# A change to a kernel

A Trainium2 kernel in raw Bass. Each change is traced through the code before it is run; then its result is given, and at the end why.

## The inputs

From the reference program:

~~~python
D_MODEL = 1024
BATCH = 1
SEQ = 512
DEPTH = 2
N_A_LAYERS = DEPTH // 2
N_B_LAYERS = DEPTH - N_A_LAYERS
EPS = 1e-5
N_MOD = 9
D_FF = 2816
FFN_HALF = 0.5
SSM_EXPAND = 2
D_INNER = SSM_EXPAND * D_MODEL
SSM_HEADDIM = 64
SSM_HEADS = D_INNER // SSM_HEADDIM
SSM_GROUPS = 8
SSM_STATE = 128
CONV_WIDTH = 4
CHUNK = 128
CONV_DIM = D_INNER + 2 * SSM_GROUPS * SSM_STATE
IN_PROJ_DIM = D_INNER + CONV_DIM + SSM_HEADS
ATT_HEADS = 16
KV_HEADS = 4
HEAD_DIM = 64
WINDOW = 128
kernel_name = "yoco_mamba2_swa_sink_macaron_adaln"
_drawn_inputs = setup_inputs
def setup_inputs(seed: int = 0) -> dict:
    key = jax.random.key(seed)
    ks = jax.random.split(key, 32)
    f32 = jnp.float32
    nrm = lambda k, shape, s: jax.random.normal(k, shape, f32) * s
    D = D_MODEL
    dt0 = jnp.exp(jax.random.uniform(ks[10], (N_A_LAYERS, SSM_HEADS), f32,
                                     np.log(1e-3), np.log(1e-1)))
    dt_bias = dt0 + jnp.log(-jnp.expm1(-dt0))
    return {
        "x": nrm(ks[0], (BATCH, SEQ, D), 1.0),
        "c": nrm(ks[1], (BATCH, D), 1.0),
        "ffn_norm_w": 1.0 + nrm(ks[2], (DEPTH, 2, D), 0.02),
        "ffn_w_gu": nrm(ks[3], (DEPTH, 2, D, 2 * D_FF), D ** -0.5),
        "ffn_w_down": nrm(ks[4], (DEPTH, 2, D_FF, D), D_FF ** -0.5),
        "mod_w": nrm(ks[5], (DEPTH, D, N_MOD * D), 0.5 * D ** -0.5),
        "mod_b": nrm(ks[6], (DEPTH, N_MOD * D), 0.02),
        "mix_norm_w": 1.0 + nrm(ks[7], (DEPTH, D), 0.02),
        "ssm_w_in": nrm(ks[8], (N_A_LAYERS, D, IN_PROJ_DIM), D ** -0.5),
        "ssm_conv_w": nrm(ks[9], (N_A_LAYERS, CONV_WIDTH, CONV_DIM), CONV_WIDTH ** -0.5),
        "ssm_conv_b": nrm(ks[11], (N_A_LAYERS, CONV_DIM), 0.02),
        "ssm_dt_bias": dt_bias,
        "ssm_a_log": jnp.log(jax.random.uniform(ks[12], (N_A_LAYERS, SSM_HEADS), f32, 1.0, 16.0)),
        "ssm_d": 1.0 + nrm(ks[13], (N_A_LAYERS, SSM_HEADS), 0.1),
        "ssm_norm_w": 1.0 + nrm(ks[14], (N_A_LAYERS, D_INNER), 0.02),
        "ssm_w_out": nrm(ks[15], (N_A_LAYERS, D_INNER, D), D_INNER ** -0.5),
        "kv_norm_w": 1.0 + nrm(ks[16], (D,), 0.02),
        "kv_mod_w": nrm(ks[17], (D, 2 * D), 0.5 * D ** -0.5),
        "kv_mod_b": nrm(ks[18], (2 * D,), 0.02),
        "w_kv": nrm(ks[19], (D, 2 * KV_HEADS * HEAD_DIM), D ** -0.5),
        "b_kv": nrm(ks[20], (2 * KV_HEADS * HEAD_DIM,), 0.02),
        "attn_w_q": nrm(ks[21], (N_B_LAYERS, D, ATT_HEADS * HEAD_DIM), D ** -0.5),
        "attn_b_q": nrm(ks[22], (N_B_LAYERS, ATT_HEADS * HEAD_DIM), 0.02),
        "attn_sinks": nrm(ks[23], (N_B_LAYERS, ATT_HEADS), 0.5),
        "attn_w_o": nrm(ks[24], (N_B_LAYERS, ATT_HEADS * HEAD_DIM, D), (ATT_HEADS * HEAD_DIM) ** -0.5),
        "attn_b_o": nrm(ks[25], (N_B_LAYERS, D), 0.02),
        "final_norm_w": 1.0 + nrm(ks[26], (D,), 0.02),
    }
def setup_inputs(seed=0):
    import zlib
    import numpy as np
    out = dict(_drawn_inputs(seed))
    spreads = {}
    factors = {'ffn_norm_w': 8.0,
     'mix_norm_w': 6.58,
     'ssm_conv_b': 21.217,
     'ssm_d': 200.0,
     'ssm_norm_w': 26.613,
     'kv_norm_w': 21.356,
     'kv_mod_b': 8.0,
     'b_kv': 64.0,
     'attn_b_q': 8.0,
     'attn_sinks': 200.0,
     'attn_b_o': 64.0,
     'final_norm_w': 23.397}
    for name, (base, spread) in spreads.items():
        noise = np.random.default_rng([zlib.crc32(name.encode()), seed]).standard_normal(out[name].shape)
        drawn = base * np.exp(spread * noise) if base else spread * noise
        out[name] = __import__('jax').numpy.asarray(drawn.astype(out[name].dtype))
    for name, factor in factors.items():
        out[name] = (out[name] * factor).astype(out[name].dtype)
    return out
~~~

## The kernel

This version passes the check below. Parts that the changes do not touch are left out, as marked.

~~~python
from contextlib import ExitStack
import concourse.bass as bass
from concourse import mybir
F32 = mybir.dt.float32
F32R = mybir.dt.float32r
ALU = mybir.AluOpType
ACT = mybir.ActivationFunctionType
AX = mybir.AxisListType
P = 128
D = 1024
T = 512
DT = D // P
# ... lines 13 to 21 left out
ONE = 1
SLAB = 8 * P
# ... lines 24 to 42 left out
 M_SH1B, M_SC1B, M_G1B, M_SHMB, M_SCMB, M_GMB, M_SH2B, M_SC2B, M_G2B) = range(20)
NMOD = 20
# ... lines 45 to 61 left out
def trunk(nc, w_stream, w_mod, w_first, w_dt, x_in, c_in, c_32_in, cols_in, ssm_cols_in, ssm_rows_in, att_rows_in, out):
    ctx = ExitStack()
    with ctx:
        def sem(name):
            return ctx.enter_context(nc.semaphore(name))
        def sb(stack, name, shape, dt=F32):
            return stack.enter_context(nc.sbuf_tensor(name, shape, dt))
        ones = sb(ctx, "ones", [P, P])
# ... lines 70 to 72 left out
        mod = sb(ctx, "mod", [P, NMOD, DT])
# ... lines 74 to 83 left out
        tmp = sb(ctx, "tmp", [P, 2, T])
        sumsq = sb(ctx, "sumsq", [P, T])
# ... lines 86 to 113 left out
                after = sb(r, "after", [P, P])
# ... lines 115 to 148 left out
        bank = [ctx.enter_context(nc.psum_tensor(f"bank{i}", [P, T], F32)) for i in range(8)]
# ... lines 150 to 161 left out
        mod_step, mod_col = sem("mod_step"), sem("mod_col")
        col_step = sem("col_step")
        half_done = sem("half_done")
        ss_step, sq_ready, x_ready, stat_done, rs_step = (
            sem("ss_step"), sem("sq_ready"), sem("x_ready"), sem("stat_done"), sem("rs_step"))
# ... lines 167 to 174 left out
        def prep_hi(act, b4, l, width=SLAB):
            s = l % RING
            act.wait_ge(raw_loaded[s], 16 * (b4 + l // RING) + 16)
            act.wait_ge(slab_used, 4 * b4 + l + 1)
            nc.scalar.activation(w_hi_sb[:, s, 0:width], raw[:, s, 0:width], ACT.Copy).then_inc(w_hi, 1)
        def prep_lo(dve, b4, l, width=SLAB):
            s = l % RING
            dve.wait_ge(w_hi, 4 * b4 + l + 1)
            nc.vector.tensor_tensor(w_lo_sb[:, s, 0:width], raw[:, s, 0:width], w_hi_sb[:, s, 0:width],
                                    ALU.subtract).then_inc(w_lo, 1)
# ... lines 185 to 197 left out
            mm.then_inc(slab_used, 1)
        half = (slice(0, T // 2), slice(T // 2, T))
        h_before = (0, 8, 24, 40, 56, 64, 80)
        PAIR = 5
# ... lines 202 to 208 stand in the diff
            return 4 * st - 2 if st else 0
        def use_pair_half(pe, b4, l, banks, m_hi, m_lo, hf, ready=None, stat=None):
            for k in range(8):
                if k == 6 and stat is not None:
# ... lines 213 to 237 left out
        def mod_block(dve, v, j, first=False):
# ... lines 239 to 244 left out
            to = mod[:, bass.ds(v, 1), j:j + 1].rearrange("p v j -> p (v j)")
            nc.vector.scalar_tensor_tensor(w, w, 1.0, c_row[:, :], ALU.mult, ALU.mult, accum_out=to).then_inc(mod_step, 1)
        def mod_collect(dve, v):
            dve.wait_ge(mod_step, 8 * v + 8)
            b = cols[:, COLS["modb"][0]:COLS["modb"][1]].rearrange("p (v j) -> p v j", j=DT)
            nc.vector.tensor_tensor(mod[:, v, :], mod[:, v, :], b[:, v, :], ALU.add).then_inc(mod_col, 1)
# ... lines 251 to 254 left out
        def square(act, st, j):
            act.wait_ge(x_ready, x_before(st) + j + 1)
            nc.scalar.activation(tmp[:, 0, :], x[:, j, :], ACT.Square).then_inc(sq_ready, 1)
        def square_half(act, st, hf):
            act.wait_ge(x_ready, x_before(st) + last_half(st, hf))
            nc.scalar.activation(tmp[:, 0, half[hf]], x[:, DT - 1, half[hf]], ACT.Square).then_inc(sq_ready, 1)
        def pair_square_half(act, hf):
            act.wait_ge(x_ready, x_before(PAIR) + 7 + 2 * hf)
            nc.scalar.activation(c_row[:, half[hf]], x[:, DT - 2, half[hf]], ACT.Square).then_inc(sq_ready, 1)
        def clear_sum(dve):
            nc.vector.memset(sumsq[:, :], 0.0)
            nc.vector.memset(tmp[:, 0, :], 0.0).then_inc(ss_step, 1)
        def add_square(dve, st, j):
            dve.wait_ge(sq_ready, ONE + x_before(st) + j)
            dve.wait_ge(ss_step, ss_before(st) + j + 1)
            nc.vector.tensor_tensor(sumsq[:, :], sumsq[:, :], tmp[:, 0, :], ALU.add).then_inc(ss_step, 1)
        def stat_tensor(pe, st, hf):
            pe.wait_ge(ss_step, ss_before(st + 1))
# ... lines 273 to 275 left out
            pe.wait_ge(sq_ready, ONE + x_before(st) + last_half(st, hf))
# ... lines 277 to 280 left out
        def rstd_scalar(act, st, hf=None):
# ... lines 282 to 287 left out
        def columns_vector(dve, count, sc, w):
            nc.vector.scalar_tensor_tensor(scale_col[:, :], mod[:, sc, :], 1.0, w, ALU.add, ALU.mult).then_inc(col_step, 1)
            dve.wait_ge(col_step, count)
# ... lines 291 to 294 left out
        def norm_vector(dve, st, hs, sh, hi, lo, hf=None, between=None):
# ... lines 296 to 298 left out
            def rest(j):
                dve.wait_ge(h_hi_ready, h0 + j + 1)
                nc.vector.scalar_tensor_tensor(lo[:, j, at], norm_tile(j, hf), mod[:, sh, j:j + 1], hi[:, j, at],
                                               ALU.add, ALU.subtract).then_inc(h_lo_ready, 1)
# ... lines 303 to 313 left out
        def norm_scalar(act, hs, sh, hi, hf=None, between=None):
            at = slice(0, T) if hf is None else half[hf]
            h0 = h_before[hs] + 8 * (hf or 0)
            for j in range(DT):
                act.wait_ge(t_ready, h0 + j + 1)
                nc.scalar.activation(hi[:, j, at], norm_tile(j, hf), ACT.Identity, bias=mod[:, sh, j:j + 1],
# ... lines 320 to 322 left out
        def first_norm_vector(dve):
# ... lines 324 to 327 left out
            def collect(g):
# ... lines 329 to 336 left out
                for v in (M_SH1A, M_SC1A):
                    made_in = bank[6 + g % 2][:, 0:2] if g and v == M_SH1A else mod[:, v, two]
                    op = nc.vector.tensor_tensor(mod[:, v, two], made_in, b[:, v, two], ALU.add)
# ... lines 340 to 343 left out
                    elif v == M_SC1A:
                        op.then_inc(first_step, 1)
                        dve.wait_ge(first_step, 1)
                    elif 2 * g + 2 == DT:
                        op.then_inc(mod_col, MOD_FIRST)
                op = nc.vector.scalar_tensor_tensor(scale_col[:, two], mod[:, M_SC1A, two], 1.0,
                                                    cols[:, w + 2 * g:w + 2 * g + 2], ALU.add, ALU.mult)
# ... lines 351 to 361 left out
            def rest(j):
                dve.wait_ge(h_hi_ready, j + 1)
                nc.vector.scalar_tensor_tensor(h_lo[:, j, :], norm_tile(j, None), mod[:, M_SH1A, j:j + 1], h_hi[:, j, :],
                                               ALU.add, ALU.subtract).then_inc(h_lo_ready, 1)
# ... lines 366 to 370 left out
            for b in range(DT // 2):
                if b:
                    sum_of(M_SC1A, 2 * b)
                    sum_of(M_SC1A, 2 * b + 1)
# ... lines 375 to 398 stand in the diff
            norm_scalar(act, hs, sh, hi, 1)
        def turn_over_vector(dve, st, hs, sh, hi, lo, n1, gate, late=False):
            def between(j):
                if j == 2 and late:
                    prep_lo(dve, n1 // 4, 1)
                if j == 2 and st == PAIR:
                    dve.wait_ge(slab_used, RING + n1 - 1)
                    pair_update_half(dve, 1)
                if j == 4:
                    dve.wait_ge(slab_used, RING + n1)
                    update_half(dve, bank[7], gate, 1)
            norm_vector(dve, st, hs, sh, hi, lo, 0, between)
            prep_lo(dve, n1 // 4, 2)
            prep_lo(dve, n1 // 4, 3)
            norm_vector(dve, st, hs, sh, hi, lo, 1)
        def pair_update_half(dve, hf):
            j = DT - 2
            nc.vector.scalar_tensor_tensor(x[:, j, half[hf]], bank[4][:, half[hf]], mod[:, M_GMB, j:j + 1],
                                           x[:, j, half[hf]], ALU.mult, ALU.add).then_inc(x_ready, 1)
        def update_half(dve, ps, gate, hf):
            nc.vector.scalar_tensor_tensor(x[:, DT - 1, half[hf]], ps[:, half[hf]], gate, x[:, DT - 1, half[hf]],
                                           ALU.mult, ALU.add).then_inc(x_ready, 1)
        def widths(l, spj):
            return 6 * P if spj == DOWN_SPJ and l % spj == spj - 1 else SLAB
        def last_tile_tensor(pe, n, spj, ps, m_hi, m_lo, ktiles, st, stat_after):
            for hf in range(2):
# ... lines 425 to 436 left out
                if hf == 0:
                    mm.then_inc(half_done, 1)
        def project_tensor(pe, n0, ktiles, spj, m_hi, m_lo, ready, st, stat_after):
            for j in range(DT - 1):
                if spj == 1 and j > 1:
                    pe.wait_ge(x_ready, x_before(st) + j - 1)
# ... lines 443 to 445 left out
            if spj == 1:
                pe.wait_ge(x_ready, x_before(st) + DT - 2)
            last_tile_tensor(pe, n0 + spj * (DT - 1), spj, (bank[5], bank[7]), m_hi, m_lo, ktiles, st, stat_after)
        def log_tables():
            nc.scalar.preload_act_table_set("natural_log")
        def silu_tables():
            nc.scalar.preload_act_table_set("silu_and_others")
        def project_scalar(act, n0, spj, st, last=False):
            log_tables()
            for j in range(DT):
                for s in range(spj):
                    l = j * spj + s + 2
                    if last and l >= DT * spj:
                        continue
                    if j < DT - 1 or l < spj * j + RING:
                        prep_hi(act, n0 // 4, l, widths(l, spj))
                if j < DT - 1:
                    square(act, st, j)
                else:
                    square_half(act, st, 0)
        def project_vector(dve, n0, spj, gate, st, last=False, mod0=None):
            clear_sum(dve)
            for j in range(DT):
                v = None if mod0 is None else mod0 + j // 2
                at = 5 * (j % 2)
                for s in range(spj):
# ... lines 472 to 474 left out
                    if last and l >= DT * spj:
                        continue
                    if j < DT - 1 or l < spj * j + RING:
                        prep_lo(dve, n0 // 4, l, widths(l, spj))
# ... lines 479 to 483 left out
                add_square(dve, st, j)
                if j < DT - 1:
                    dve.wait_ge(slab_used, RING + n0 + (j + 1) * spj)
                    nc.vector.scalar_tensor_tensor(x[:, j, :], bank[4 + j % 2][:, :], gate(j), x[:, j, :],
                                                   ALU.mult, ALU.add).then_inc(x_ready, 1)
                else:
                    dve.wait_ge(half_done, st)
                    update_half(dve, bank[5], gate(j), 0)
            if mod0 is not None:
                dve.wait_ge(mod_col, mod0 + MOD_DOWN)
        def ffn_turns(eng, mod0, turn, halved):
# ... lines 495 to 500 left out
            elif halved:
# ... lines 502 to 505 left out
            else:
                with eng.Fori(0, MOD_GU) as v:
                    for part in range(2):
                        turn(2 * v + part, mod0 + v, part)
# ... lines 510 to 518 stand in the diff
                w = slice(k * P, (k + 1) * P)
                for l in range(2 * u, 2 * u + 2):
                    if k == 0:
                        pe.wait_ge(w_lo, l + 1)
                    mm = product3(bank[l][:, :], w_hi_sb[:, l, w], w_lo_sb[:, l, w], h_hi[:, k, :], h_lo[:, k, :],
                                  k == 0, k == 7)
                    if k == 7:
                        mm.then_inc(slab_used, 1)
            def shift_rows(b):
                pe.wait_ge(first_loaded[2 * b], 16)
                if b == 1:
                    pe.wait_ge(c_32_ready, 1)
                if b == 3:
                    pe.wait_ge(rows_copied, 1)
                w = first_mod[:, 2 * b:2 * b + 2, :].rearrange("p j d -> p (j d)")
                for k in range(DT):
                    g = slice(32 * (k % 4), 32 * (k % 4) + 32)
                    mm = nc.tensor.matmul(bank[4 + b % 2][g, 0:2 * P], c_32[:, k, :], w[:, k * 2 * P:(k + 1) * 2 * P],
                                          start=k < 4, stop=k >= 4)
                mm.then_inc(rows_made, 1)
            def shift_columns(b):
                pe.wait_ge(rows_copied, b)
                for t in range(2):
# ... lines 542 to 561 stand in the diff
                b4 = n0 // 4 + i
                ready = lambda j: pe.wait_ge(h_lo_ready, h_before[hs] + j + 1)
                if first and k == 0:
                    first_quad(pe)
                    pe.wait_ge(a_ready, ONE + 1)
                    return
                if first:
# ... lines 569 to 572 left out
                    pe.wait_ge(a_ready, ONE + FT * k + 1)
# ... lines 574 to 577 left out
            project_tensor(pe, n0 + GU_SLABS, FT, DOWN_SPJ, a_hi, a_lo,
                           lambda f: pe.wait_ge(a_lo_ready, ONE + FT * k + f + 1), st, 3)
        def ffn_scalar(act, k, n0, st, mod0=None, halved=False, last=False, between=None):
            def turn(i, v, part, first=False):
                b4 = n0 // 4 + i
                def preps(u):
                    prep_hi(act, b4, 2 * u + 2)
                    prep_hi(act, b4, 2 * u + 3)
                def leave(u):
                    f = 2 * i + u
                    act.wait_ge(slab_used, RING + 4 * b4 + 2 * u + 1)
                    act.wait_ge(a_ready, ONE + FT * k + f)
                    nc.scalar.activation(tmp[:, 0, :], bank[2 * u][:, :], ACT.Silu).then_inc(silu_done, 1)
                    act.wait_ge(a_ready, ONE + FT * k + f + 1)
                    nc.scalar.activation(a_hi[:, f, :], tmp[:, 1, :],
# ... lines 593 to 607 left out
        def ffn_vector(dve, k, n0, g, st, mod0, cols_before, halved=False, last=False, between=None):
            def turn(i, v, part, first=False):
# ... lines 610 to 619 left out
                def leave(u):
# ... lines 621 to 623 left out
                    dve.wait_ge(a_lo_ready, ONE + FT * k + f)
# ... lines 625 to 644 left out
            nc.vector.tensor_scalar(gate_col[:, :], mod[:, g, :], 0.5, None, ALU.mult).then_inc(col_step, 1)
# ... lines 646 to 699 left out
        def ssm_tensor(pe):
# ... lines 701 to 741 left out
            def group_stat(g):
                pe.wait_ge(gsum_ready, g + 1)
                nc.tensor.matmul(stat_bank(g), ones[:, :], zs[:, 0, :], start=True, stop=True).then_inc(gstat_done, 1)
            def group(g):
# ... lines 746 to 774 left out
                for c in range(NCH):
# ... lines 776 to 781 left out
                    else:
                        if c < 2:
                            pe.wait_ge(z_read, 2 * g + c + 1)
                            pe.wait_ge(y_lo_ready, ONE + 8)
# ... lines 786 to 795 left out
            for j in range(4):
                out_slab(4 + j, 8, out_bank(j), lambda f: pe.wait_ge(y_lo_ready, ONE + f + 1))
            for j in range(4, DT - 1):
                pe.wait_ge(x_ready, x_before(2) + (j - 3 if j < 6 else j - 1))
                for part in range(2):
                    out_slab(2 * j + part, 8 * part, out_bank(j))
            pe.wait_ge(x_ready, x_before(2) + DT - 2)
# ... lines 803 to 817 left out
        def conv_vector(dve, g, pp, t, ps):
            y = conv_tile(pp, t)
            dve.wait_ge(conv_init, 4 * g + t + 1)
            for back in range(1, 4):
                if back > 1:
                    dve.wait_ge(conv_step, 3 * (4 * g + t) + back - 1)
                nc.vector.scalar_tensor_tensor(y[:, back:], ps[:, 0:T - back], conv_cols(g, t, 3 - back),
                                               y[:, back:], ALU.mult, ALU.add).then_inc(conv_step, 1)
# ... lines 826 to 843 left out
        def ssm_scalar(act):
# ... lines 845 to 861 left out
            nc.scalar.activation(tmp[:, 1, 0:P], bank[6][:, 2 * P:3 * P], ACT.Copy).then_inc(rows_ready, 1)
            nc.scalar.activation(tmp[:, 1, P:2 * P], bank[6][:, 3 * P:4 * P], ACT.Exp).then_inc(rows_ready, 1)
            act.wait_ge(rows_ready, 2)
            act.dma_start(sums_rows.rearrange("c g (h l) -> (c g h) l", h=HPG), tmp[:, 1, 0:P]).then_inc(rows_stored, 16)
            act.dma_start(decay_rows.rearrange("g (n l) -> (g n) l", l=P), tmp[:, 1, P:2 * P]).then_inc(rows_stored, 16)
            def z_copy(g, t):
                act.wait_ge(slab_used, RING + S_IN + 4 + 6 * g + t + 1)
                if t == 0:
                    act.wait_ge(gstat_done, ONE + g)
# ... lines 871 to 892 left out
            def norm(g):
                act.wait_ge(gstat_done, ONE + g + 1)
# ... lines 895 to 902 left out
                elif g < last_group:
                    fall_exp(g + 1, 0)
                for t in range(2):
                    act.wait_ge(yn_ready, 2 * g + t + 1)
                    nc.scalar.activation(y_hi[:, 2 * g + t, :], tmp[:, t, :], ACT.Copy).then_inc(y_hi_ready, 1)
            def group(g):
                pp = g % 2
                first, last = g == 0, g == last_group
                l0 = 4 + 6 * g
                used = RING + S_IN + l0
                def scan(c):
                    falls(g, c)
                    fall_exp(g, c)
                def skip():
                    act.wait_ge(y_lo_ready, ONE + 2 * g)
# ... lines 918 to 921 left out
                    for t in range(2):
                        k = SSM_CONV + 2 * g + t
                        nc.scalar.activation(tmp[:, t, :], xs[:, pp, t, :], ACT.Copy,
# ... lines 925 to 927 left out
                def gated():
                    act.wait_ge(gate_ready, g + 1)
                    nc.scalar.activation(zs[:, :, :], tmp[:, :, :], ACT.Square).then_inc(gsq_ready, 1)
                if first:
                    scan(0)
                elif g == 1:
                    falls(1, 0)
                    norm(0)
# ... lines 936 to 947 stand in the diff
                    next_conv(2)
                for t in range(2):
                    act.wait_ge(z_read, 2 * g + t + 1)
                    nc.scalar.activation(zs[:, t, :], zs[:, t, :], ACT.Silu).then_inc(silu_z, 1)
                if last:
                    gated()
                    log_tables()
# ... lines 955 to 957 left out
                if first:
                    next_conv(3)
                    silu_tiles(act, g + 1, 1 - pp, range(2, 4))
                    prep_hi(act, n4, l0 + 8)
                    gated()
                    prep_hi(act, n4, l0 + 9)
                else:
                    prep_hi(act, n4, l0 + 8)
                    gated()
                    next_conv(3)
                    prep_hi(act, n4, l0 + 9)
# ... lines 969 to 971 left out
                    log_tables()
# ... lines 973 to 975 left out
            for j in range(DT):
                for l in ((6 + j,) if j < 4 else (2 * j + 2, 2 * j + 3)):
                    prep_hi(act, S_OUT // 4, l)
                if j < DT - 1:
                    square(act, 2, j)
                else:
                    square_half(act, 2, 0)
        def ssm_vector(dve):
# ... lines 984 to 992 left out
            nc.vector.tensor_scalar(from_mid[0:HDIM, :], upto[0:HDIM, :], -1.0, None, ALU.add).then_inc(from_mid_ready, 1)
            prep_lo(dve, n4, 4)
# ... lines 995 to 998 left out
            link(nc.vector.tensor_tensor(v.rearrange("p (c h) -> p c h", c=NCH),
                                         bank[5][:, 0:NCH * HEADS].rearrange("p (c h) -> p c h", c=NCH), bias, ALU.add))
# ... lines 1001 to 1037 left out
            def mix_parts(g, c):
                dve.wait_ge(turned, 4 * g + c + 1)
                xt = bank[4][:, 0:2 * P].rearrange("p (h d) -> p h d", h=HPG)
                dt = by_head(dt_tok, c, g).unsqueeze(2).broadcast_to([P, HPG, HDIM])
                nc.vector.tensor_tensor(gm_t[:, :], cb, upto[:, :], ALU.mult).then_inc(g_ready, 1)
                nc.vector.tensor_tensor(x_dt[:, :, :], xt, dt, ALU.mult)
                if c < NCH - 1:
                    dd = by_head(dd_tok, c, g).unsqueeze(2).broadcast_to([P, HPG, HDIM])
                    nc.vector.tensor_tensor(x_dec[:, :, :], xt, dd, ALU.mult)
                    nc.vector.tensor_copy(b_tok[:, :], bank[4][:, 2 * P:3 * P])
                if c:
                    d = decays[:, c - 1, :, :]
                    dve.wait_ge(decays_loaded, 16 * (g + 1))
                    nc.vector.tensor_tensor(d, d, bc[:, g % 2, 1, chunk[c]].unsqueeze(1).broadcast_to([P, HPG, P]),
                                            ALU.mult)
            def mix_decays(g, c):
                dve.wait_ge(g_ready, 4 * g + c + 1)
                dve.wait_ge(el_ready, 4 * g + c + 1)
                e = el[:, c % 2, :, :]
                nc.vector.tensor_tensor(e, e, gm_t[:, :].unsqueeze(1).broadcast_to([P, HPG, P]),
                                        ALU.mult).then_inc(mixed, 1)
            def group(g):
                pp = g % 2
                first, last = g == 0, g == last_group
                l0 = 4 + 6 * g
                def carry(c):
                    new = bank[6][:, 0:HPG * HDIM]
                    flat = state[:, :, :].rearrange("p q n -> p (q n)")
                    if c:
                        cd = cd_all[:, :].rearrange("p (g c h) -> p g c h", g=GROUPS, c=NCH)[:, g, c, :]
                        heads = flat.rearrange("p (h d) -> p h d", h=HPG)
                        dve.wait_ge(y_done, 4 * g + c + 1)
                        nc.vector.tensor_tensor(heads, heads, cd.unsqueeze(2).broadcast_to([P, HPG, HDIM]),
                                                ALU.mult).then_inc(state_step, 1)
                        dve.wait_ge(state_step, 2 * g + c)
                        dve.wait_ge(st_done, 3 * g + c + 1)
                        nc.vector.tensor_tensor(flat, flat, new, ALU.add).then_inc(state_ready, 1)
                    else:
                        dve.wait_ge(st_done, 3 * g + 1)
                        nc.vector.tensor_copy(flat, new).then_inc(state_ready, 1)
                    dve.wait_ge(state_ready, 3 * g + c + 1)
                def gather(c):
                    t = tmp[:, :, chunk[c]]
                    if c == 0:
                        dve.wait_ge(xd_ready, 2 * g + 2)
                    dve.wait_ge(y_done, 4 * g + c + 1)
                    nc.vector.tensor_tensor(t, t, y_bank(c), ALU.add).then_inc(y_step, 1)
                def next_conv(t):
                    conv_vector(dve, g + 1, 1 - pp, t, bank[t % 2])
                def gated():
                    dve.wait_ge(silu_z, 2 * g + 2)
                    dve.wait_ge(y_step, 4 * g + 4)
                    nc.vector.tensor_tensor(tmp[:, :, :], tmp[:, :, :], zs[:, :, :], ALU.mult).then_inc(gate_ready, 1)
                def add_squares():
                    dve.wait_ge(gsq_ready, g + 1)
                    nc.vector.tensor_tensor(zs[:, 0, :], zs[:, 0, :], zs[:, 1, :], ALU.add).then_inc(gsum_ready, 1)
                if g < 2:
                    mix_parts(g, 0)
                    mix_decays(g, 0)
                if g == 1:
                    norm(0)
# ... lines 1099 to 1110 stand in the diff
                gather(NCH - 1)
                gated()
                if last:
                    add_squares()
                elif first:
                    prep_lo(dve, n4, l0 + 8)
                    add_squares()
                    prep_lo(dve, n4, l0 + 9)
                    return
                else:
                    next_conv(2)
                    add_squares()
                    prep_lo(dve, n4, l0 + 8)
                    next_conv(3)
                    prep_lo(dve, n4, l0 + 9)
                    mix_parts(g + 1, 0)
                norm(g)
            def norm(g):
                dve.wait_ge(grs_step, 2 * g + 2)
                dve.wait_ge(gate_ready, g + 1)
                for t in range(2):
                    k = SSM_CONV + 16 + 2 * g + t
                    nc.vector.scalar_tensor_tensor(tmp[:, t, :], tmp[:, t, :], ssm_cols[:, k:k + 1],
                                                   rstd[:, :], ALU.mult, ALU.mult).then_inc(yn_ready, 1)
                if 0 < g < last_group:
                    mix_decays(g + 1, 0)
                for t in range(2):
                    dve.wait_ge(y_hi_ready, 2 * g + t + 1)
                    nc.vector.tensor_tensor(y_lo[:, 2 * g + t, :], tmp[:, t, :], y_hi[:, 2 * g + t, :],
# ... lines 1140 to 1142 left out
            dve.wait_ge(y_lo_ready, ONE + 16)
            clear_sum(dve)
            for j in range(DT):
                for l in ((6 + j,) if j < 4 else (2 * j + 2, 2 * j + 3)):
                    prep_lo(dve, S_OUT // 4, l)
                add_square(dve, 2, j)
                if j < DT - 1:
                    dve.wait_ge(slab_used, RING + S_OUT + (5 + j if j < 4 else 2 * j + 2))
                    nc.vector.scalar_tensor_tensor(x[:, j, :], out_bank(j), mod[:, M_GMA, j:j + 1], x[:, j, :],
                                                   ALU.mult, ALU.add).then_inc(x_ready, 1)
                else:
                    dve.wait_ge(half_done, 2)
                    update_half(dve, bank[1], mod[:, M_GMA, j:j + 1], 0)
# ... lines 1156 to 1182 left out
        def kv_vector(dve):
# ... lines 1184 to 1188 left out
            for l in range(2):
                nc.vector.tensor_tensor(v_all[:, 2 * l:2 * l + 2, :], bank[2 + l][:, :].rearrange("p (c d) -> p c d", c=2),
                                        att_rows[:, 0:KV * HDIM].unsqueeze(1).broadcast_to([P, 2, KV * HDIM]),
                                        ALU.add).then_inc(v_ready, 1)
# ... lines 1193 to 1197 left out
        early_done, early_added, late_done = sem("early_done"), sem("early_added"), sem("late_done")
        UNITS = 2 * DT
        EARLY = 6
# ... lines 1201 to 1204 left out
        def att_tensor(pe):
            n4 = S_Q // 4
            ready = lambda j: pe.wait_ge(h_lo_ready, h_before[5] + j + 1)
            def scores(u):
# ... lines 1209 to 1211 left out
                if hf == 0:
                    pe.wait_ge(q_ready, ONE + t + 1)
                if u:
                    pe.wait_ge(masked, ONE + 2 * u)
# ... lines 1216 to 1236 left out
            def values(u):
# ... lines 1238 to 1241 left out
                if hf == 0 and t < 2:
                    pe.wait_ge(q_ready, ONE + 3 + t)
                if hf == 0 and t > 1:
                    pe.wait_ge(o_lo_ready, ONE + t - 1)
# ... lines 1246 to 1257 left out
            def query_steps(t, k0, k1):
                if k0 == 0:
                    pe.wait_ge(w_lo, 4 * n4 + t + 1)
                    pe.wait_ge(q_ready, ONE + (t - 3 if t < 6 else t - 1))
# ... lines 1262 to 1267 left out
            def output_step(l, j, k, ps, start, stop):
                w = slice((j % 2 * 4 + k % 4) * P, (j % 2 * 4 + k % 4 + 1) * P)
                pe.wait_ge(o_lo_ready, ONE + k + 1)
                return product3(ps[:, :], w_hi_sb[:, l % RING, w], w_lo_sb[:, l % RING, w],
                                o_hi[:, k, :], o_lo[:, k, :], start, stop)
            def step(i):
# ... lines 1274 to 1277 left out
                if k == 0:
                    pe.wait_ge(w_lo, S_O + j // 2 + 1)
                    if j < 2:
                        pe.wait_ge(q_ready, ONE + 7 + j)
# ... lines 1282 to 1286 left out
            def late_steps(j, k0, k1):
                if k0 == 4:
                    pe.wait_ge(w_lo, S_O + EARLY // 2 + j // 2 + 1)
                    if j in (2, 3):
                        pe.wait_ge(early_added, EARLY - 3 + j)
                for k in range(k0, k1):
                    mm = output_step(EARLY // 2 + j // 2, j, k, bank[LATE[j]], k == 4, k == 7)
                if k1 == 8:
                    mm.then_inc(slab_used if j % 2 else late_done, 1)
# ... lines 1296 to 1308 left out
            for u in range(UNITS):
                turn(u)
                step(3 * u)
                if u + 3 < UNITS:
                    scores(u + 3)
                step(3 * u + 1)
# ... lines 1315 to 1323 stand in the diff
                    if hf == 0:
                        pe.wait_ge(w_lo, S_O + j + 1)
                        pe.wait_ge(x_ready, x_before(PAIR) + j - 5)
                    elif j == DT - 2:
                        pe.wait_ge(x_ready, x_before(PAIR) + 7)
                    ps = bank[(4, (5, 7)[hf])[j - (DT - 2)]][:, half[hf]]
                    for k in range(8):
# ... lines 1331 to 1334 left out
                        if hf == 1 and j == DT - 2 and k == 3:
                            stat_tensor(pe, PAIR, 0)
                    mm.then_inc(slab_used if hf else late_done if j == DT - 2 else half_done, 1)
        def att_scalar(act):
# ... lines 1339 to 1357 left out
            def output_hi(t):
                act.wait_ge(o_done, ONE + 2 * t + 2)
# ... lines 1360 to 1363 left out
            prep_hi(act, n4, 4)
            prep_hi(act, n4, 5)
# ... lines 1366 to 1369 left out
            for u in range(UNITS):
# ... lines 1371 to 1377 left out
                if u in PREP_AT:
                    prep_hi(act, n4, PREP_AT[u])
                if u < DT:
                    act.wait_ge(gb_step, 1)
                    nc.scalar.activation(x[:, u, :], x[:, u, :], ACT.Identity, bias=gb_o[:, u:u + 1]).then_inc(gb_step, 1)
# ... lines 1383 to 1397 stand in the diff
            b = COLS["b_q"][0]
            sinks = att_rows[:, KV * HDIM:]
            nc.vector.tensor_scalar(bq8[:, :], cols[:, b:b + DT], HDIM ** -0.5, None, ALU.mult).then_inc(bq_ready, 1)
            nc.vector.tensor_tensor(gb_o[:, :], mod[:, M_GMB, :], col("b_o"), ALU.mult).then_inc(gb_step, 1)
            nc.vector.tensor_scalar(less_sinks[:, :], sinks, -1.0, None, ALU.mult)
            def mask_and_max(u):
# ... lines 1404 to 1408 left out
                for ab in range(2):
                    dve.wait_ge(scored, ONE + 2 * u + ab + 1)
                    nc.vector.tensor_tensor(probs[:, u % 4, 2 * ab:2 * ab + 2, :].rearrange("p b k -> p (b k)")[:, lo:],
                                            bank[4 + ab][:, lo:], mask[:, :, :].rearrange("p b k -> p (b k)")[:, lo:],
                                            ALU.add).then_inc(masked, 1)
                dve.wait_ge(masked, ONE + 2 * u + 2)
# ... lines 1415 to 1420 left out
                nc.vector.tensor_tensor(four(2), by_tile(sinks), four(1), ALU.add).then_inc(max_step, 1)
            def normalise(u):
# ... lines 1423 to 1425 left out
                nc.vector.tensor_tensor(st[:, 4, :], st[:, 3, :], st[:, 2, :], ALU.add).then_inc(den_step, 1)
# ... lines 1427 to 1437 left out
            def add_early(j):
# ... lines 1439 to 1444 left out
                nc.vector.scalar_tensor_tensor(x[:, j, :], bank[j % 2][:, :], mod[:, M_GMB, j:j + 1], x[:, j, :],
                                               ALU.mult, ALU.add).then_inc(early_added, 1)
            prep_lo(dve, n4, 4)
            dve.wait_ge(att_consts, 6)
            mask_and_max(0)
            prep_lo(dve, n4, 5)
            mask_and_max(1)
            normalise(0)
            for u in range(UNITS):
# ... lines 1454 to 1459 left out
                if u in (9, 10, 11, 13, 14):
                    add_early((9, 10, 11, 13, 14).index(u))
                if u - 1 in PREP_AT:
                    prep_lo(dve, n4, PREP_AT[u - 1])
# ... lines 1464 to 1483 stand in the diff
                    dve.wait_ge(late_done, j // 2 + 1)
# ... lines 1485 to 1490 stand in the diff
        def _(sp):
            def load_first(m):
                sp.dma_start(first_mod[:, m, :], w_mod[m]).then_inc(first_loaded[m], 16)
            sp.dma_start(c_32[:, :, :].rearrange("p k m -> p (k m)"), c_32_in).then_inc(c_32_loaded, 16)
# ... lines 1495 to 1588 left out
        def _(pool):
            nc.gpsimd.memset(ones[:, :], 1.0).then_inc(slab_used, RING)
# ... lines 1591 to 1624 left out
        def _(act):
            act.wait_ge(c_32_loaded, 16)
            nc.scalar.activation(c_32[:, :, :], c_32[:, :, :], ACT.Silu).then_inc(c_32_ready, 1)
            for j in range(DT):
                act.wait_ge(x_loaded if j < 4 else x_rest_loaded, 16)
                nc.scalar.activation(first_sq[:, j, :], x[:, j, :], ACT.Square).then_inc(first_sq_ready, 1)
# ... lines 1631 to 1783 left out
~~~

## The check

Each version is built for the chip and then run in the instruction-level simulator with its race detector on. The run must end, and the outputs must be finite and agree with the reference within bounds. A version can fail by a data race, a semaphore race, a deadlock, NaN or inf, wrong values, a read of memory that it has not written, or a refusal by the build. The simulator fills memory that was never written with NaN and refuses most reads of bytes that still belong to an earlier tile.

## Change 1, to the kernel above

~~~diff
--- before.py
+++ after.py
@@ -202,7 +202,7 @@
         def x_before(st):
             return 9 * (st - 1) + (st > PAIR)
         def ss_before(st):
-            return 9 * (st - 1) - (st > PAIR)
+            return 9 * (st - 1) - 2 * (st > PAIR)
         def last_half(st, hf):
             return 8 + hf * (2 if st == PAIR else 1)
         def rs_before(st):
@@ -375,24 +375,30 @@
                     collect(b)
                 scaled(2 * b)
                 scaled(2 * b + 1)
-                if b < 2:
-                    prep_lo(dve, 0, 2 * b)
+                if b == 0:
+                    prep_lo(dve, 0, 0)
                 rest(2 * b)
-                if b < 2:
-                    prep_lo(dve, 0, 2 * b + 1)
+                if b == 0:
+                    prep_lo(dve, 0, 1)
                 rest(2 * b + 1)
+                if b == 1:
+                    prep_lo(dve, 0, 2)
+                    prep_lo(dve, 0, 3)
         def turn_over_scalar(act, st, hs, sh, hi, n1, late=False):
             def between(j):
                 if j == 0 and late:
                     prep_hi(act, n1 // 4, 1)
+                if j == 2 and late:
+                    prep_hi(act, n1 // 4, 2)
                 if j == 3 and st == PAIR:
                     pair_square_half(act, 1)
-                if j == 3:
-                    log_tables()
                 if j == 4:
                     square_half(act, st, 1)
-                if j in (5, 6):
-                    prep_hi(act, n1 // 4, j - 3)
+                if j == DT - 1:
+                    if not late:
+                        prep_hi(act, n1 // 4, 2)
+                    prep_hi(act, n1 // 4, 3)
+                    log_tables()
             rstd_scalar(act, st, 0)
             norm_scalar(act, hs, sh, hi, 0, between)
             rstd_scalar(act, st, 1)
@@ -510,9 +516,9 @@
                 turn(turns - 1, None, 0)
         def down_mod(mod0):
             return None if mod0 is None else mod0 + MOD_GU
-        def keep_warm(pe, count):
+        def keep_warm(pe, count, b=7):
             for _ in range(count):
-                nc.tensor.matmul(bank[7][:, 0:P], ones[:, :], ones[:, :], start=True, stop=True)
+                nc.tensor.matmul(bank[b][:, 0:P], ones[:, :], ones[:, :], start=True, stop=True)
         def first_quad(pe):
             def pair_step(u, k):
                 pe.wait_ge(h_lo_ready, k + 1)
@@ -542,20 +548,23 @@
                     mm = nc.tensor.matmul(bank[6 + b % 2][:, t:t + 1], shift_row[:, b % 2, t * P:(t + 1) * P],
                                           spare[:, 16:17], start=True, stop=True)
                 mm.then_inc(shift_turned, 1)
+            shift_rows(1)
             pair_step(0, 0)
-            shift_rows(1)
+            shift_columns(1)
             pair_step(0, 1)
-            shift_columns(1)
-            for b in range(2, DT // 2 + 1):
-                for k in (2 * b - 2, 2 * b - 1):
-                    more = b < DT // 2 and k % 2 == 0
-                    pair_step(0, k)
-                    if more:
-                        shift_rows(b)
-                    pair_step(1, k - 2)
-                    if more:
-                        shift_columns(b)
-            pair_step(1, 6)
+            keep_warm(pe, 12, 4)
+            pair_step(0, 2)
+            shift_rows(2)
+            pair_step(0, 3)
+            shift_columns(2)
+            pair_step(1, 0)
+            pair_step(1, 1)
+            shift_rows(3)
+            pair_step(1, 2)
+            shift_columns(3)
+            for k in range(4, 8):
+                pair_step(0, k)
+                pair_step(1, k - 1)
             pair_step(1, 7)
         def ffn_tensor(pe, k, n0, hs, st, mod0=None, halved=False):
             def turn(i, v, part, first=False):
@@ -936,12 +945,14 @@
                 else:
                     z_copy(g, 0)
                 skip()
+                if g == 1:
+                    scan(1)
                 for c in range(NCH):
                     if c == 1:
                         z_copy(g, 1)
                     if c > 1 and not last:
                         next_conv(c - 2)
-                    if c:
+                    if c > 1 or c and g != 1:
                         scan(c)
                     prep_hi(act, n4, l0 + c + 4)
                 if not last:
@@ -1099,12 +1110,19 @@
                 for c in range(NCH):
                     if c > 1 and not last:
                         next_conv(c - 2)
-                    if c:
+                    if c == 1 and g == 1:
+                        carry(0)
+                        mix_parts(1, 1)
+                        gather(0)
+                        mix_decays(1, 1)
+                        prep_lo(dve, n4, l0 + 4)
+                    elif c:
                         carry(c - 1)
                         gather(c - 1)
                         mix_parts(g, c)
                         mix_decays(g, c)
-                    prep_lo(dve, n4, l0 + c + 4)
+                    if c or g != 1:
+                        prep_lo(dve, n4, l0 + c + 4)
                 if first:
                     next_conv(2)
                     next_conv(3)
@@ -1315,9 +1333,9 @@
                 step(3 * u + 2)
                 values(u)
             for k0, k1 in ((4, 7), (7, 8)):
-                for j in range(4):
+                for j in range(2):
                     late_steps(j, k0, k1)
-            for j in range(4, EARLY):
+            for j in range(2, EARLY):
                 late_steps(j, 4, 8)
             for hf in range(2):
                 for j in (DT - 2, DT - 1):
@@ -1383,15 +1401,15 @@
             output_hi(DT - 1)
             log_tables()
             prep_hi(act, n4, 14)
-            for j in range(DT):
-                if j in (2, 4, 6):
-                    prep_hi(act, n4, 14 + j // 2)
-                if j < EARLY:
-                    square(act, PAIR, j)
-                elif j == EARLY:
-                    pair_square_half(act, 0)
-                else:
-                    square_half(act, PAIR, 0)
+            for j in range(EARLY):
+                act.wait_ge(x_ready, x_before(PAIR) + j + 1)
+                nc.scalar.activation(tmp[:, j % 2, :], x[:, j, :], ACT.Square).then_inc(sq_ready, 1)
+                if j == 2:
+                    prep_hi(act, n4, 15)
+            pair_square_half(act, 0)
+            square_half(act, PAIR, 0)
+            prep_hi(act, n4, 16)
+            prep_hi(act, n4, 17)
         PREP_AT = {0: 6, 2: 7, 3: 8, 4: 9, 6: 10, 8: 11, 11: 12, 14: 13}
         def att_vector(dve):
             n4 = S_Q // 4
@@ -1464,20 +1482,13 @@
             add_early(EARLY - 1)
             output_lo(DT - 1)
             prep_lo(dve, n4, 14)
-            clear_sum(dve)
+            nc.vector.memset(sumsq[:, :], 0.0).then_inc(ss_step, 1)
             dve.wait_ge(early_added, EARLY)
-            for j in range(DT):
-                if j in (2, 4, 6):
-                    prep_lo(dve, n4, 14 + j // 2)
-                if j == DT - 1:
-                    dve.wait_ge(half_done, PAIR)
-                    update_half(dve, bank[5], mod[:, M_GMB, j:j + 1], 0)
-                    break
-                add_square(dve, PAIR, j)
-                if j == EARLY:
-                    dve.wait_ge(late_done, EARLY // 2 + 1)
-                    pair_update_half(dve, 0)
-                    continue
+            def add_late_square(j):
+                dve.wait_ge(sq_ready, ONE + x_before(PAIR) + j + 1)
+                dve.wait_ge(ss_step, ss_before(PAIR) + j + 1)
+                nc.vector.tensor_tensor(sumsq[:, :], sumsq[:, :], tmp[:, j % 2, :], ALU.add).then_inc(ss_step, 1)
+            for j in range(EARLY):
                 if j % 2:
                     dve.wait_ge(slab_used, RING + S_O + EARLY // 2 + j // 2 + 1)
                 else:
@@ -1485,6 +1496,17 @@
                 late = bank[4 + j] if j < 2 else bank[j - 2]
                 nc.vector.scalar_tensor_tensor(x[:, j, :], late[:, :], mod[:, M_GMB, j:j + 1], x[:, j, :],
                                                ALU.mult, ALU.add).then_inc(x_ready, 1)
+                if j:
+                    add_late_square(j - 1)
+                if j == 2:
+                    prep_lo(dve, n4, 15)
+            dve.wait_ge(late_done, EARLY // 2 + 1)
+            pair_update_half(dve, 0)
+            add_late_square(EARLY - 1)
+            dve.wait_ge(half_done, PAIR)
+            update_half(dve, bank[5], mod[:, M_GMB, DT - 1:DT], 0)
+            prep_lo(dve, n4, 16)
+            prep_lo(dve, n4, 17)
         mods0 = MOD_FIRST
         mods1 = MOD_FIRST + MOD_FFN
         @block.sync
~~~

### Trace

1. The diff in order.
 - `ss_before`: subtracts 2 instead of 1 past PAIR; `ss_step` thresholds.
 - `first_norm_vector`: `prep_lo` of slabs 2 and 3 moves after `rest(3)`; `w_lo`.
 - `turn_over_scalar`: `prep_hi` 2 and 3 and `log_tables` move; `w_hi`.
 - `keep_warm` gains a bank argument. `first_quad` reorders `shift_rows`, `shift_columns` and `pair_step`, with 12 warm matmuls into bank 4.
 - `ssm_scalar`: for g == 1, `scan(1)` moves before the chunk loop.
 - `ssm_vector`: for g == 1, `mix_parts(1, 1)` precedes `gather(0)`, and `prep_lo` l0+4 is late; `x_dt`, `x_dec`, `b_tok`, `gm_t`, `el`.
 - `att_tensor`: only late tiles 0 and 1 are split at k = 7.
 - `att_scalar` and `att_vector`: squares alternate `tmp[:, j % 2, :]`; the tmp memset goes; preps 15 to 17 move.

2. `ss_step` count, PAIR = 5. `ss_before(5)` = 36. The sumsq memset gives 37, and `add_late_square` j = 0..5 gives 38 to 43. `ss_before(6)` = 45 - 2 = 43, which is what `stat_tensor` waits for. Stage 6's `clear_sum` brings 44, and `add_square(6, 0)` waits for 43 + 0 + 1 = 44. The counts agree.

3. `sq_ready`: `add_late_square(j)` waits `ONE + x_before(PAIR) + j + 1`, so j + 1 squares are done; each reads the slot its square wrote. Six squares plus `pair_square_half(0)` and `square_half(0)` make 8, equal to `last_half(5, 0)`. x_ready counts stay 6 + 2 + 2 = 10.

4. Can square j overwrite `tmp[:, j % 2, :]` before `add_late_square(j - 2)` read it? Square 2 waits for x_ready 3, incremented by update 2. The Vector sequence is update 0, update 1, add 0, update 2, add 1, update 3, add 2. Add 0 precedes update 2 on that queue, strict FIFO by the Trainium skill's tensor engine page. Square 5 needs update 5, behind add 3. `square_half(PAIR, 0)` overwrites slot 0 after x_ready 8, from `update_half`, behind adds 4 and 5. Closed. The removed tmp memset only fed the old j = 0 add of zeros; every new read now follows a square. Any attention-time reader of `tmp[:, 1, :]` lies in left-out lines.

5. Does the moved prep of slab 15 lock up? Scalar does `prep_hi(15)` after square 2, which needs update 2, which needs `late_done` 2 (late tile 2). `prep_hi(15)` needs slab_used RING + S_Q + 12, given by late tile 1 if S_O is S_Q + 8. Vector's `prep_lo(15)` follows add 1, which needs square 1 only. The tensor queue wants slab 15 for j = 7, hf = 0, after all late tiles. No cycle. Slabs 16 and 17 come after `update_half`, which needs `half_done` from j = 7, hf 0; nothing there needs slab 16.

6. Late tiles: `late_steps(0,4,7)`, `(1,4,7)`, `(0,7,8)`, `(1,7,8)`, then 2 to 5 whole. k1 == 8 occurs once per tile: late_done goes 1, 2, 3 for tiles 0, 2, 4, slab_used once for 1, 3, 5. Tile 2 waits `early_added` 5 and tile 3 waits 6; `add_early(5)` precedes `output_lo(7)` on Vector, which `(0,7,8)` already needs. Banks 0 to 5 by tile are unchanged.

7. `turn_over_scalar`: a late `prep_hi` 2 waits for slab n1-2 at j = 2. For three slabs a tile that slab is released by the second half of the last tile, issued on the tensor queue; the half-0 statistic it includes has already finished for `rstd_scalar(act, st, 0)`. Vector at j = 4 waits slab_used RING + n1 on its own. `prep_hi` 3 at j = 7 needs the same count; `prep_lo` 2 and 3 come after `norm_vector` half 0. The w_hi order 1, 2, 3 holds. `log_tables` only moves a table load.

8. `first_quad`. pair_step(0, k) runs k = 0, 1, 2, 3 then 4..7; pair_step(1, k) runs 0, 1, 2 then 3..6 and 7. Complete, with start at 0 and stop at 7. pair_step(1, 0) wants w_lo 3 and 4, produced after `rest(3)`; pair_step(0, 3) already needed `rest(3)`. Vector's `collect(1)` needs columns 1, issued after pair_step(0, 0) (h_lo_ready 1, from b = 0). `collect(2)` needs columns 2, before pair_step(0, 4). `collect(3)` needs columns 3, also before. No cycle.

9. Banks there: `shift_rows(1)` uses bank 5, rows 2 bank 4, rows 3 bank 5 behind rows_copied 1. The warm matmuls write `bank[4][:, 0:P]`, and rows 2 start afresh later on the same in-order queue; its reader waits for rows 2. Columns 3 rewrite bank 7, read by `collect(1)`; pair_step(0, 3) waited for h_lo_ready 4, issued after `collect(1)`. `shift_rows(1)` no longer follows an h_lo_ready wait, so an earlier reader of bank 5 would be exposed; no printed line has one in the opening, which is mostly left out.

10. SSM, g = 1. Does deferring `prep_lo` l0+4 starve the tensor queue? `z_copy` shows l0 and l0+1 are z slabs; l0+4 refills the ring place l0 frees and lies four slabs ahead. `carry(0)` and `gather(0)` need chunk 0 results. No need for l0+4 appears before them; the chunk lines are left out. Scalar's `scan(1)` before `z_copy(1, 1)` keeps el_ready's order; its waits are left out.

11. Does `mix_parts(1, 1)` overwrite `x_dt` while y of chunk 0 still reads it? Formerly `gather(0)` waited y_done 5 first. Now only `carry(0)` stands before it, with st_done 4, plus turned 6. Those cover the read if the y matmuls precede the state matmuls on the tensor queue, where the Trainium skill says matmuls complete in program order. `carry` for c > 0 waits y_done, multiplies the state, and only then waits st_done; with state first that second wait would be redundant, so y then state is indicated. The issuing lines are left out. `x_dec` and `b_tok` feed the state product and are covered by st_done.

12. PSUM and `el`: y of chunk 1 still waits on `mixed`, incremented by `mix_decays(1, 1)`, after `gather(0)`. `gm_t` is read by `mix_decays(1, 0)`, which increments `mixed`; y of chunk 0 waits on that, and the st_done 4 that `carry(0)` waits for comes after it on the tensor queue, so its rewrite is in order.

13. Weighing: the counts close and no wait cycle appears. The riskiest access is the `x_dt` write in `mix_parts(1, 1)`, closed by `dve.wait_ge(st_done, 3 * g + 1)` under the order inferred in step 11. If that inference fails and turned 6 does not cover the read either, a data race comes first. The forecast is a pass.

Verdict before the run: it passes the check (chance of passing: 73 in 100).

### Result

The version passed the check. It also gave the right result on a Trainium2 chip.

## Why change 1 passed

A near version failed with a data race:

~~~text
PsumBankConflict: PSUM bank conflict (core 0): DVE READ(bank7) and the earlier PE WRITE(bank7) both use PSUM bank 7, partitions 0-31, and nothing orders them: the earlier instruction is PE instruction #75 and engine DVE is only synchronized with PE instructions through #60.
Prior Instruction I-6186 :  PE Matmult out=[dt.float32@bank7_set:[[512, 128], [1, 128]]] in=[dt.float32@ones_set:[[128, 128], [1, 128]], dt.float32@ones_set:[[128, 128], [1, 128]]] start_tensor_calc=True stop_tensor_calc=True tile_size=(128, 128) tile_position=(0, 0) 
[cut]
~~~

From that version to this one:

~~~diff
--- before.py
+++ after.py
@@ -517,7 +517,7 @@
         def down_mod(mod0):
             return None if mod0 is None else mod0 + MOD_GU
-        def keep_warm(pe, count):
+        def keep_warm(pe, count, b=7):
             for _ in range(count):
-                nc.tensor.matmul(bank[7][:, 0:P], ones[:, :], ones[:, :], start=True, stop=True)
+                nc.tensor.matmul(bank[b][:, 0:P], ones[:, :], ones[:, :], start=True, stop=True)
         def first_quad(pe):
             def pair_step(u, k):
@@ -553,5 +553,5 @@
             shift_columns(1)
             pair_step(0, 1)
-            keep_warm(pe, 12)
+            keep_warm(pe, 12, 4)
             pair_step(0, 2)
             shift_rows(2)
~~~

The opening could most easily have broken at the twelve warm matmuls between `pair_step(0, 1)` and `pair_step(0, 2)`. `shift_columns(1)` has just written `bank[6 + b % 2]`, which is bank 7 for b = 1. `collect(1)` on the Vector engine then takes `bank[6 + g % 2][:, 0:2]`, again bank 7, as `made_in`. Between them the Tensor queue waits only for h_lo_ready 2, from b = 0. Nothing makes it wait for that read.

`keep_warm(pe, 12, 4)` puts the warm products in bank 4. The next printed opening use of bank 4 is `shift_rows(2)`, later on the same queue. The PSUM page has matmuls start and complete in program order, and `start=k < 4` begins those sums afresh.

The near version differs only in that argument and wrote bank 7. The message names a PE write of ones times ones to bank7, PE instruction #75, against a Vector read ordered only through #60. The read is likely `collect(1)`; its id is cut. No chip run of the near version is shown; the PSUM page says two engines in one bank and quadrant at once raise an error.

The later rewrite of bank 7 by `shift_columns(3)` is held by `pair_step(0, 3)`, which waits for h_lo_ready 4, issued after `collect(1)`.

The trace in hindsight. The forecast was right. Step 9 decided the warm matmuls: bank 4, then rows 2 on the same in-order queue, and h_lo_ready 4 before columns 3 rewrite bank 7. It did not ask what bank 7, the default of `keep_warm`, would have met, so the sharpest risk was closed without being named; step 13 ranked `x_dt` first instead.

Step 11's order of y before state was inferred from `carry`, and step 12's wait on `mixed`, step 10's need for l0+4, step 7's late calls and step 9's earlier bank 5 reader rested on left-out lines. The simulator pass shows no race or hang there in that run; the chip run shows the right result.

To carry over. When filler matmuls are inserted into a reordered opening, list which engine still has to read the bank they write and find the Tensor-queue wait that covers that read; same-queue order protects only against other Tensor writes, and not against those from a different row tile in the same bank and quadrant.
